# A change to a kernel

A Trainium2 kernel in Tile. Each change is traced through the code before it is run; then its result is given, and at the end why.

## The inputs

From the reference program:

~~~python
D_MODEL = 1024
BATCH = 1
SEQ = 512
DEPTH = 2
HEAD_DIM = 64
N_SB_HEADS = 12
SB_WIDTH = N_SB_HEADS * HEAD_DIM
N_MEM_HEADS = 4
MEM_WIDTH = N_MEM_HEADS * HEAD_DIM
MEM_TOKENS = 256
MIX_WIDTH = SB_WIDTH + MEM_WIDTH
POOL_WINDOWS = (2, 4, 8, 16)
N_POOL_GROUPS = len(POOL_WINDOWS)
POOL_WIDTH = SB_WIDTH
POOL_GROUP = POOL_WIDTH // N_POOL_GROUPS
D_FF = -(-8 * D_MODEL // (3 * 256)) * 256
SB_BLOCK = 128
N_A_LAYERS = DEPTH // 2
N_B_LAYERS = DEPTH - N_A_LAYERS
EPS = 1e-6
kernel_name = "yoco_pool_stickbreak_hybrid"
_drawn_inputs = setup_inputs
def setup_inputs(seed: int = 0) -> dict:
    key = jax.random.key(seed)
    ks = jax.random.split(key, 24)
    f32 = jnp.float32
    out_gain = (2.0 * DEPTH) ** -0.5
    def w(k, shape, fan_in, gain=1.0):
        return jax.random.normal(k, shape, f32) * (gain * fan_in ** -0.5)
    def g(k, shape):
        return 1.0 + 0.05 * jax.random.normal(k, shape, f32)
    na, nb = N_A_LAYERS, N_B_LAYERS
    return {
        "x": jax.random.normal(ks[0], (BATCH, SEQ, D_MODEL), f32),
        "mem": jax.random.normal(ks[1], (BATCH, MEM_TOKENS, D_MODEL), f32),
        "mem_norm": g(ks[2], (D_MODEL,)),
        "a_norm_mix": g(ks[3], (na, D_MODEL)),
        "a_w_in": w(ks[4], (na, D_MODEL, MIX_WIDTH), D_MODEL),
        "a_w_group": w(ks[5], (na, N_POOL_GROUPS, POOL_GROUP, POOL_GROUP), POOL_GROUP),
        "a_scale": g(ks[6], (na, POOL_WIDTH)),
        "a_w_mem_kv": w(ks[7], (na, D_MODEL, 2 * MEM_WIDTH), D_MODEL),
        "a_w_out": w(ks[8], (na, MIX_WIDTH, D_MODEL), MIX_WIDTH, out_gain),
        "a_norm_ffn": g(ks[9], (na, D_MODEL)),
        "a_w_gu": w(ks[10], (na, D_MODEL, 2 * D_FF), D_MODEL),
        "a_w_down": w(ks[11], (na, D_FF, D_MODEL), D_FF, out_gain),
        "kv_norm": g(ks[12], (D_MODEL,)),
        "w_kv": w(ks[13], (D_MODEL, 2 * SB_WIDTH), D_MODEL),
        "b_norm_mix": g(ks[14], (nb, D_MODEL)),
        "b_w_q": w(ks[15], (nb, D_MODEL, MIX_WIDTH), D_MODEL),
        "b_w_mem_kv": w(ks[16], (nb, D_MODEL, 2 * MEM_WIDTH), D_MODEL),
        "b_w_out": w(ks[17], (nb, MIX_WIDTH, D_MODEL), MIX_WIDTH, out_gain),
        "b_norm_ffn": g(ks[18], (nb, D_MODEL)),
        "b_w_gu": w(ks[19], (nb, D_MODEL, 2 * D_FF), D_MODEL),
        "b_w_down": w(ks[20], (nb, D_FF, D_MODEL), D_FF, out_gain),
        "final_norm": g(ks[21], (D_MODEL,)),
    }
def setup_inputs(seed=0):
    import zlib
    import numpy as np
    out = dict(_drawn_inputs(seed))
    spreads = {}
    factors = {'mem_norm': 8.0,
     'a_norm_mix': 3.14,
     'a_scale': 2.838,
     'a_norm_ffn': 2.81,
     'kv_norm': 4.167,
     'b_norm_mix': 8.0,
     'b_norm_ffn': 3.206}
    for name, (base, spread) in spreads.items():
        noise = np.random.default_rng([zlib.crc32(name.encode()), seed]).standard_normal(out[name].shape)
        drawn = base * np.exp(spread * noise) if base else spread * noise
        out[name] = __import__('jax').numpy.asarray(drawn.astype(out[name].dtype))
    for name, factor in factors.items():
        out[name] = (out[name] * factor).astype(out[name].dtype)
    return out
~~~

## The kernel

This version passes the check below. Parts that the changes do not touch are left out, as marked.

~~~python
from contextlib import ExitStack
import numpy as np
import concourse.bass as bass
import concourse.tile as tile
from concourse import mybir
from concourse.masks import make_identity
from concourse._compat import with_exitstack
F32 = mybir.dt.float32
F32R = mybir.dt.float32r
AF = mybir.ActivationFunctionType
ALU = mybir.AluOpType
AX = mybir.AxisListType
PSUM = bass.MemoryType.PSUM
P = 128
S = 512
D = 1024
KD = D // P
# ... lines 18 to 38 stand in the diff
    "ev": "tb kf om ob qf qkf memraw",
    "ss": "ssq",
    "rb": "rb",
}.items():
    for _n in _names.split():
        TAG_OF[_n] = _tag
QKV_GROUPS = [
    [("q", 6), ("q", 7)],
    [("k", 0), ("q", 0), ("k", 1), ("q", 1)],
    [("k", 2), ("q", 2), ("k", 3), ("q", 3)],
# ... lines 49 to 56 stand in the diff
        nc = self.nc
# ... lines 58 to 64 stand in the diff
        nc.scalar.dma_start(self.gains, a["gains"])
        self.ident = self.const.tile([P, P], F32, name="ident")
        make_identity(nc, self.ident)
        self.ones = self.const.tile([P, 1], F32, name="ones")
# ... lines 69 to 74 stand in the diff
        tag = TAG_OF[name]
        return self.tp.tile([P, cols], dtype, tag=tag, name=name, bufs=SLOTS[tag])
    def small(self, name, cols):
        return self.tp.tile([P, 4], F32, tag=name, name=name, bufs=4)[:, :cols]
    def ps(self, name, tag="at"):
        return self.pp.tile([P, S], F32, tag=tag, name=name, bufs=NACC if tag == "acc" else 8 - NACC)
    def any_ps(self, name):
        self.turn = (self.turn + 1) % 8
        return self.ps(name, "acc" if self.turn < NACC else "at")
    def gain(self, g, k):
# ... lines 85 to 103 stand in the diff
        else:
            for c0, c1, g in gains:
                nc.scalar.activation(wh[:, c0:c1], w[:, c0:c1], AF.Copy, scale=self.gain(g, k))
                nc.vector.scalar_tensor_tensor(
                    out=wl[:, c0:c1], in0=w[:, c0:c1], scalar=self.gain(g, k),
                    in1=wh.bitcast(F32)[:, c0:c1], op0=ALU.mult, op1=ALU.subtract)
        return wh, wl
    def split(self, src, name="sp"):
        cols = src.shape[-1]
        h = self.t(name + "h", F32R, cols)
        lo = self.t(name + "l", F32R, cols)
        self.nc.scalar.copy(h, src)
        self.nc.vector.tensor_tensor(out=lo, in0=src, in1=h.bitcast(F32), op=ALU.subtract)
        return h, lo
    def mm3(self, ps, wh, wl, xh, xl, first, last):
        mm = self.nc.tensor.matmul
        mm(ps, wh, xh, start=first, stop=False)
        mm(ps, wh, xl, start=False, stop=False)
        mm(ps, wl, xh, start=False, stop=last)
    def stat_add(self, st, src, eng):
        nc = self.nc
        first = "acc" not in st
        sq = self.t("ssq" if first else "sq", F32, src.shape[-1])
        nc.scalar.activation(sq, src, AF.Square)
        if first:
# ... lines 129 to 167 stand in the diff
            yield ps
    def xr(self, k):
        return self.xh[k], self.xl[k]
# ... lines 171 to 186 stand in the diff
                    u1 = self.t("u1")
# ... lines 188 to 244 stand in the diff
        nc.vector.scalar_tensor_tensor(
            out=v[:, :, 64:128], in0=src, scalar=rs, in1=v.bitcast(F32)[:, :, 0:64], op0=ALU.mult, op1=ALU.subtract)
        return v
    def transpose_block(self, blocks, q0):
        nc = self.nc
        tp = self.ps("tp")
        for i, blk in enumerate(blocks):
            nc.tensor.transpose(tp[:, i * P:(i + 1) * P], blk, self.ident)
        return self.split(tp[:, :len(blocks) * P], "at")
    def finish_head(self, av, o, r):
# ... lines 255 to 261 stand in the diff
        z = self.ps("zm")
        for i in range(2):
            t = 2 * pr + i
            nc.tensor.matmul(z[:, i * M:(i + 1) * M], qs[:, t * P:(t + 1) * P], kh, start=True, stop=False)
# ... lines 266 to 283 stand in the diff
        d0 = qb * P
        z = self.ps("zs")
        q = qs[:, d0:end]
# ... lines 287 to 294 stand in the diff
                                channel_multiplier=1, compare_op=ALU.is_gt, fill=0.0)
        it = self.t("it")
        nc.vector.tensor_tensor_scan(out=it[:, :end][:, ::-1], data0=nb[:, :end][:, ::-1],
                                     data1=nb[:, :end][:, ::-1], initial=1.0, op0=ALU.mult, op1=ALU.bypass)
        nc.vector.tensor_tensor(out=be[:, :end - 1], in0=be[:, :end - 1], in1=it[:, 1:end], op=ALU.mult)
        return be
    def heads(self, nh, nu, lag, ready, weights, nkb, blocks, v, vready, done):
        wts, avs, ats = {}, {}, {}
        q = []
        def weigh(h, i):
            while not ready(h):
                yield
            wts[h, i] = weights(h, i)
        def turn(h, kb):
            ats[h, kb] = self.transpose_block(blocks(wts, h, kb), kb)
        def apply(h, kb):
# ... lines 311 to 322 left out
        for s in range(total):
# ... lines 324 to 334 left out
            yield
def weave(main, *sides, n=1.0):
    last, due = None, 0.0
    for last in main:
        due += n
        while due >= 1.0:
            due -= 1.0
            for side in sides:
                if next(side, 0) != 0:
                    break
    return last
def drain(g):
    for _ in g:
        pass
@with_exitstack
def trunk_kernel(ctx: ExitStack, tc: tile.TileContext, a, out):
# ... lines 351 to 377 stand in the diff
            if h % 2 == 0:
                o[h // 2] = net.t("om")
            net.finish_head(av, o[h // 2], (h % 2) * 64)
            if h % 2:
# ... lines 382 to 441 stand in the diff
                    net.mm3(ps[o], wh[:, b], wl[:, b], ph[3 * sg + i], pl[3 * sg + i],
                            i == ins[o][0], i == ins[o][-1])
            yield
        for o in range(3):
            n = 3 * sg + o
            h, lo = net.t("mixh", F32R), net.t("mixl", F32R)
            nc.scalar.activation(h, ps[o], AF.Copy, scale=net.ascale(n))
            nc.vector.scalar_tensor_tensor(out=lo, in0=ps[o], scalar=net.ascale(n), in1=h.bitcast(F32),
# ... lines 450 to 464 stand in the diff
        h, lo = net.split(m2, "mem")
        for i in range(2):
            b = slice(i * M, (i + 1) * M)
# ... lines 468 to 491 stand in the diff
                    next(ma)
                ps = next(g)
                next(ma, None)
        for ps in g:
            pass
        for i in range(4):
            n = 4 * ng + i
            x[n] = net.old_x(n, ps[i])
            net.new_x(n, x[n])
            net.stat_add(st, x[n], nc.gpsimd)
    st = net.ffn("a", G_AFFN, x, st)
    qst, kst = [None] * 16, [None] * 12
    qm = [None] * 4
    box = {}
    vt = {}
# ... lines 507 to 543 stand in the diff
        def done(h, av):
            if h % 2 == 0:
                o[h // 2] = net.t("ob")
            net.finish_head(av, o[h // 2], (h % 2) * 64)
            if h % 2:
                mh[h // 2], ml[h // 2] = net.split(o[h // 2], "mix")
# ... lines 550 to 567 stand in the diff
                    next(att)
                ps = next(g)
        for ps in g:
            pass
        for i in range(4):
            n = 4 * ng + i
            x[n] = net.old_x(n, ps[i])
            net.new_x(n, x[n])
            net.stat_add(st, x[n], nc.gpsimd)
    net.ffn("b", G_BFFN, x, st, final=True)
def _feature_major(x):
    x = np.asarray(x)[0]
    return np.ascontiguousarray(x.T.reshape(-1, P, x.shape[0]).transpose(1, 0, 2))
def _chunks(bricks, cb=2):
    b = np.stack(bricks)
    n, p, c = b.shape
    return np.ascontiguousarray(b.reshape(n // cb, cb, p, c).transpose(0, 2, 1, 3))
def _rows(w, k):
    return w[k * P:(k + 1) * P]
def _by_k(w, cols, ks=None):
    ks = range(w.shape[0] // P) if ks is None else ks
    return [_rows(w, k)[:, cols] for k in ks]
def kernel(**inputs):
# ... lines 591 to 593 left out
    arr = {"x": _feature_major(w["x"]), "mem": _feature_major(w["mem"])}
    gains = [w["mem_norm"], w["a_norm_mix"][0], w["a_norm_ffn"][0], w["kv_norm"], w["b_norm_mix"][0],
             w["b_norm_ffn"][0], w["final_norm"], w["a_scale"][0]]
    arr["gains"] = np.ascontiguousarray(np.concatenate([g.reshape(-1, P).T for g in gains], axis=1))
    halves = [slice(0, 512), slice(512, 1024)]
    cols = [np.concatenate([np.arange(n * P, (n + 1) * P) for n in ns]) for ns in IN_GROUPS]
    arr["a_in"] = _chunks([b for c in cols for b in _by_k(w["a_w_in"][0], c)])
    arr["a_out"] = _chunks([b for c in halves for b in _by_k(w["a_w_out"][0], c, A_ORDER)])
    arr["b_out"] = _chunks([b for c in halves for b in _by_k(w["b_w_out"][0], c, B_ORDER)])
    for l in "ab":
        arr[f"{l}_mem"] = _chunks(_by_k(w[f"{l}_w_mem_kv"][0], slice(0, 512)))
        gu, dn = w[f"{l}_w_gu"][0], w[f"{l}_w_down"][0]
        bl = []
        for j in range(0, NJ, 2):
            cols = np.concatenate([np.arange(c, c + P) for c in (j * P, FF + j * P, (j + 1) * P, FF + (j + 1) * P)])
# ... lines 609 to 628 stand in the diff
    for k, v in arr.items():
# ... lines 630 to 636 stand in the diff
    return np.ascontiguousarray(y.transpose(1, 0, 2).reshape(D, S).T)[None]
~~~

## The check

Each version is built for the chip and then run in the instruction-level simulator with its race detector on. The run must end, and the outputs must be finite and agree with the reference within bounds. A version can fail by a data race, a semaphore race, a deadlock, NaN or inf, wrong values, a read of memory that it has not written, or a refusal by the build. The simulator fills memory that was never written with NaN and refuses most reads of bytes that still belong to an earlier tile. Tile gives a tile its slot at its first write; tiles of one tag take their slots in the order in which the code first writes them, while other ready work may be reordered; a deadlock over slots is found when the kernel is built.

## Change 1, to the kernel above

~~~diff
--- before.py
+++ after.py
@@ -18,21 +18,26 @@
 M = 256
 FF = 2816
 NJ = FF // P
-PARTS = [(0, 8), (8, 16), (16, 22)]
+PARTS = {
+    "a": [((0, 8), [(0, 8)]), ((8, 16), [(8, 16)]), ((16, 22), [(16, 22)])],
+    "b": [((0, 8), [(0, 8)]), ((8, 16), [(8, 16)]), ((16, 22), [(16, 18)])],
+}
+LAST = (18, 22)
 EPS = 1e-6
 SCALE = 0.125
 G_MEM, G_AMIX, G_AFFN, G_KV, G_BMIX, G_BFFN, G_FIN = range(7)
 WINDOWS = (2, 4, 8, 16)
-IN_GROUPS = [(3, 4, 5, 6), (0, 1, 2, 7)]
-A_ORDER = (3, 4, 5, 6, 0, 1, 2, 7)
+IN_GROUPS = [(6, 7, 4, 5), (0, 1, 2, 3)]
+A_ORDER = (0, 1, 2, 3, 4, 5, 6, 7)
 B_ORDER = (6, 7, 0, 1, 2, 3, 4, 5)
 NRAW = 4
-SLOTS = {"xs": 16, "hm": 22, "kq": 16, "wt": 8, "nb": 4, "at": 4, "ev": 4, "ss": 2, "rb": 3}
+SLOTS = {"xs": 16, "hm": 16, "kq": 8, "v": 8, "k2": 6, "hl": 2, "wt": 8, "nb": 3, "at": 4, "ev": 3, "ss": 1, "rb": 3}
 TAG_OF = {}
 for _tag, _names in {
     "xs": "xh xl",
-    "hm": "hh hl mixh mixl memh meml khl v4",
-    "kq": "xin x qs kh kl pph ppl",
+    "hm": "hh hl mixh mixl memh meml v4_a_mem",
+    "kq": "xin qs khl_a_mem",
+    "v": "vs khl_b_mem v4_b_mem",
     "wt": "pt be u s pf sg",
     "nb": "nb it g1 u1 sq bc o",
     "at": "ath atl",
@@ -49,8 +54,37 @@
     [("k", 4), ("q", 4), ("k", 5), ("q", 5)],
 ]
 NACC = 4
-RA = (1.0, 1.0, 1.0)
-B_PLAN = [(("g", 0), 0), (("g", 1), 1), (("v", 0), 1), (("g", 2), 1.4), (("g", 3), 1.4), (("v", 1), 1)]
+AHEAD = 2
+WARM = 20
+RA = (0.6, 1.0, 1.0, 1.0)
+B_PLAN = [(("g", 0), 0), (("g", 1), 1), (("v", 0), 0.6), (("g", 2), 1.2), (("v", 1), 0.6), (("g", 3), 1.2), (("v", 2), 0.6)]
+def _plan():
+    k8 = list(range(KD))
+    def ffn(l, g):
+        out = []
+        for (j0, j1), downs in PARTS[l]:
+            for _ in range(j0, j1, 2):
+                out.append((f"{l}_gu", k8, [(0, 512, g)]))
+            for d0, d1 in downs:
+                out += [(f"{l}_down", list(range(d0, d1)), None)] * 2
+        if l == "b":
+            out.append(("b_last", list(range(*LAST)) * 2, None))
+        return out
+    def qk(gi):
+        return f"b_qk{gi}", k8, [(i * P, (i + 1) * P, G_KV if t == "k" else G_BMIX)
+                                 for i, (t, _) in enumerate(QKV_GROUPS[gi])]
+    plan = []
+    for l in "ab":
+        plan += [("a_in", k8, [(0, 512, G_AMIX)]), (f"{l}_mem", k8, [(0, 512, G_MEM)])]
+    plan += [("a_group", list(range(6)), None)]
+    plan += [("a_out", k8, None)] * 2
+    plan += ffn("a", G_AFFN)
+    for (t, i), _ in B_PLAN:
+        plan.append((f"b_v{i}", k8, [(0, 256, G_KV)]) if t == "v" else qk(i))
+    plan += [("b_out", k8, None)] * 2
+    plan += ffn("b", G_BFFN)
+    return plan
+PLAN = _plan()
 class Net:
     def __init__(self, ctx, tc, a, out):
         self.ctx, self.tc, self.nc, self.a, self.out = ctx, tc, tc.nc, a, out
@@ -58,7 +92,6 @@
         self.const = ctx.enter_context(tc.tile_pool(name="const", bufs=1))
         self.wp = ctx.enter_context(tc.tile_pool(name="wp", bufs=4))
         self.tp = ctx.enter_context(tc.tile_pool(name="tp", bufs=1))
-        self.vp = ctx.enter_context(tc.tile_pool(name="vp", bufs=4))
         self.pp = ctx.enter_context(tc.tile_pool(name="pp", bufs=1, space=PSUM))
         self.turn = 0
         self.gains = self.const.tile([P, 7 * KD + 6], F32, name="gains")
@@ -69,6 +102,10 @@
         nc.gpsimd.memset(self.ones, 1.0)
         self.mhalf = self.const.tile([P, 4], F32, name="mhalf")
         nc.gpsimd.memset(self.mhalf, -0.5)
+        warm = self.ps("warm")
+        for i in range(WARM):
+            nc.tensor.transpose(warm[:, (i % 4) * P:(i % 4 + 1) * P], self.ident, self.ident)
+        self.feed, self.ahead = self.bricks(), []
         self.xh = [None] * KD
         self.xl = [None] * KD
     def t(self, name, dtype=F32, cols=S):
@@ -85,19 +122,41 @@
         return self.gains[:, g * KD + k:g * KD + k + 1]
     def ascale(self, n):
         return self.gains[:, 7 * KD + n:7 * KD + n + 1]
-    def stream(self, name):
-        w = self.a[name]
-        nch, _, cb, cols = w.shape
-        for c in range(nch):
-            t = self.wp.tile([P, cb, cols], F32, tag="wraw", name=f"wr_{name}_{c}", bufs=NRAW)
-            self.nc.sync.dma_start(t, w[c])
-            for b in range(cb):
-                yield t[:, b, :]
-    def wsplit(self, w, k, gains=None):
+    def bricks(self):
+        at, chunk = {}, {}
+        for name, ks, gains in PLAN:
+            w = self.a[name]
+            _, _, cb, cols = w.shape
+            for k in ks:
+                i = at.get(name, 0)
+                at[name] = i + 1
+                c, b = divmod(i, cb)
+                if b == 0:
+                    t = self.wp.tile([P, cb, cols], F32, tag="wraw", name=f"wr_{name}_{c}", bufs=NRAW)
+                    if i == 0 and name == "a_in":
+                        for j in range(cb):
+                            self.nc.sync.dma_start(t[:, j, :], w[c, :, j, :])
+                    else:
+                        self.nc.sync.dma_start(t, w[c])
+                    chunk[name] = t
+                yield name, self.wsplit(chunk[name][:, b, :], k, gains, name == "b_last")
+    def next_brick(self, name):
+        while len(self.ahead) <= AHEAD:
+            nxt = next(self.feed, None)
+            if nxt is None:
+                break
+            self.ahead.append(nxt)
+        got, parts = self.ahead.pop(0)
+        assert got == name
+        return parts
+    def wsplit(self, w, k, gains=None, stays=False):
         nc = self.nc
         cols = w.shape[-1]
-        wh = self.wp.tile([P, cols], F32R, tag="wh", name="wh", bufs=4)
-        wl = self.wp.tile([P, cols], F32R, tag="wl", name="wl", bufs=4)
+        if stays:
+            wh, wl = self.t("xh", F32R), self.t("xl", F32R)
+        else:
+            wh = self.wp.tile([P, cols], F32R, tag="wh", name="wh", bufs=4)
+            wl = self.wp.tile([P, cols], F32R, tag="wl", name="wl", bufs=4)
         if gains is None:
             nc.scalar.copy(wh, w)
             nc.vector.tensor_tensor(out=wl, in0=w, in1=wh.bitcast(F32), op=ALU.subtract)
@@ -129,39 +188,56 @@
             st["acc"] = sq
         else:
             eng.tensor_tensor(out=st["acc"], in0=st["acc"], in1=sq, op=ALU.add)
-    def stat_end(self, st):
-        nc = self.nc
-        acc = st["acc"]
-        width = acc.shape[-1]
+    def stat_rs(self, st, more=()):
+        nc = self.nc
+        sums = [st["acc"], *more]
+        width = sums[0].shape[-1]
         nt = width // P
         ps = self.ps("ps_ss")
         for t in range(nt):
-            nc.tensor.matmul(ps[:, t:t + 1], acc[:, t * P:(t + 1) * P], self.ones, start=True, stop=True)
+            for i, acc in enumerate(sums):
+                nc.tensor.matmul(ps[:, t:t + 1], acc[:, t * P:(t + 1) * P], self.ones, start=i == 0,
+                                 stop=i == len(sums) - 1)
         var = self.small("var", nt)
         nc.vector.tensor_scalar(out=var, in0=ps[:, :nt], scalar1=1.0 / D, scalar2=EPS, op0=ALU.mult, op1=ALU.add)
         rs = self.small("rs", nt)
         nc.gpsimd.tensor_tensor(out=rs, in0=var, in1=self.mhalf[:, :nt], op=ALU.pow)
         bc = self.t("bc", F32, width)
         nc.vector.tensor_copy(bc.rearrange("p (t f) -> p t f", t=nt), rs.unsqueeze(2).broadcast_to([P, nt, P]))
+        st["bc"] = bc
+        return rs
+    def stat_rb(self, st, in_psum=False):
+        nc = self.nc
+        bc = st["bc"]
+        width = bc.shape[-1]
         pb = self.ps("ps_bc")
-        for t in range(nt):
+        for t in range(width // P):
             nc.tensor.transpose(pb[:, t * P:(t + 1) * P], bc[:, t * P:(t + 1) * P], self.ident)
+        if in_psum:
+            return pb[:, :width]
         rb = self.t("rb", F32, width)
         nc.scalar.copy(rb, pb[:, :width])
-        return rs, rb
+        return rb
+    def scales(self, rs):
+        sp, sn = self.small("sp", 4), self.small("sn", 4)
+        self.nc.vector.tensor_scalar(out=sp, in0=rs, scalar1=SCALE, scalar2=None, op0=ALU.mult)
+        self.nc.vector.tensor_scalar(out=sn, in0=rs, scalar1=-SCALE, scalar2=None, op0=ALU.mult)
+        return sp, sn
     def new_x(self, n, src):
         self.xh[n], self.xl[n] = self.split(src, "x")
     def old_x(self, n, src):
         nc = self.nc
-        x = self.t("x")
+        if n % 2 == 0:
+            self.xpair = self.tp.tile([P, 2, S], F32, tag="k2", name="x", bufs=SLOTS["k2"])
+        x = self.xpair[:, n % 2, :]
         nc.vector.tensor_tensor(out=x, in0=src, in1=self.xh[n].bitcast(F32), op=ALU.add)
         nc.vector.tensor_tensor(out=x, in0=x, in1=self.xl[n].bitcast(F32), op=ALU.add)
         return x
-    def gemm(self, bricks, ks, rhs, nb, gains=None, alone=False):
+    def gemm(self, name, ks, rhs, nb, alone=False):
         ps = [self.any_ps("acc") if alone else self.ps("acc", "acc") for _ in range(nb)]
         for i, k in enumerate(ks):
-            wh, wl = self.wsplit(next(bricks), k, gains)
             xh, xl = rhs(k)
+            wh, wl = self.next_brick(name)
             for n in range(nb):
                 b = slice(n * P, (n + 1) * P)
                 self.mm3(ps[n], wh[:, b], wl[:, b], xh, xl, i == 0, i == len(ks) - 1)
@@ -171,16 +247,15 @@
     def ffn(self, name, gidx, x, st, final=False):
         nc = self.nc
         rb = None
-        gu = self.stream(f"{name}_gu")
-        dn = self.stream(f"{name}_down")
         nst = {}
-        for pi, (j0, j1) in enumerate(PARTS):
-            end = pi == len(PARTS) - 1
-            hs = []
+        hs = {}
+        for pi, ((j0, j1), downs) in enumerate(PARTS[name]):
             for j in range(j0, j1, 2):
-                for ps in self.gemm(gu, range(KD), self.xr, 4, [(0, 512, gidx)], True):
-                    if rb is None:
-                        rb = self.stat_end(st)[1]
+                for k, ps in enumerate(self.gemm(f"{name}_gu", range(KD), self.xr, 4, True)):
+                    if rb is None and k == 3:
+                        self.stat_rs(st)
+                    if rb is None and k == 6:
+                        rb = self.stat_rb(st)
                 for i in range(2):
                     g1 = self.t("g1")
                     nc.vector.tensor_tensor(out=g1, in0=ps[2 * i], in1=rb, op=ALU.mult)
@@ -188,57 +263,82 @@
                     nc.vector.tensor_tensor(out=u1, in0=ps[2 * i + 1], in1=rb, op=ALU.mult)
                     sg = self.t("sg")
                     nc.scalar.activation(sg, g1, AF.Sigmoid)
-                    nc.gpsimd.tensor_tensor(out=u1, in0=g1, in1=u1, op=ALU.mult)
+                    nc.vector.tensor_tensor(out=u1, in0=g1, in1=u1, op=ALU.mult)
                     nc.vector.tensor_tensor(out=u1, in0=u1, in1=sg, op=ALU.mult)
-                    hs.append(self.split(u1, "h"))
-            for ng in range(2):
-                for ps in self.gemm(dn, range(j1 - j0), lambda k: hs[k], 4, None, True):
-                    pass
-                for i in range(4):
-                    n = 4 * ng + i
-                    nc.vector.tensor_tensor(out=x[n], in0=ps[i], in1=x[n], op=ALU.add)
-                    if end:
-                        if not final:
+                    hs[j + i] = self.split(u1, "h")
+            for d0, d1 in downs:
+                end = d1 == NJ
+                for ng in range(2):
+                    for ps in self.gemm(f"{name}_down", range(d0, d1), lambda k: hs[k], 4, True):
+                        pass
+                    for i in range(4):
+                        n = 4 * ng + i
+                        nc.vector.tensor_tensor(out=x[n], in0=ps[i], in1=x[n], op=ALU.add)
+                        if end:
                             self.new_x(n, x[n])
-                        self.stat_add(nst, x[n], nc.vector if final else nc.gpsimd)
+                            self.stat_add(nst, x[n], nc.vector)
         if final:
-            rb = self.stat_end(nst)[1]
+            self.finish(hs, x)
+        return nst
+    def finish(self, hs, x):
+        nc = self.nc
+        ks = range(*LAST)
+        w = [[self.next_brick("b_last") for _ in ks] for _ in range(2)]
+        for th in range(2):
+            tok = slice(th * M, (th + 1) * M)
+            st, tail = {}, []
             for n in range(KD):
-                o = self.t("o")
-                nc.vector.scalar_tensor_tensor(
-                    out=o, in0=x[n], scalar=self.gain(G_FIN, n), in1=rb, op0=ALU.mult, op1=ALU.mult)
-                nc.sync.dma_start(self.out[:, n, :], o)
-        return nst
-    def stack_q(self, qf):
-        nc = self.nc
+                ps = self.any_ps("last")[:, :M]
+                b = slice((n % 4) * P, (n % 4 + 1) * P)
+                for i, k in enumerate(ks):
+                    wh, wl = w[n // 4][i]
+                    self.mm3(ps, wh[:, b], wl[:, b], hs[k][0][:, tok], hs[k][1][:, tok], i == 0, i == len(ks) - 1)
+                nc.vector.tensor_tensor(out=x[n][:, tok], in0=ps, in1=x[n][:, tok], op=ALU.add)
+                if n < KD - 1:
+                    self.stat_add(st, x[n][:, tok], nc.vector)
+                else:
+                    self.stat_add(tail_st := {}, x[n][:, tok], nc.vector)
+                    tail.append(tail_st["acc"])
+            self.stat_rs(st, tail)
+            rb = self.stat_rb(st, True)
+            for n in range(0, KD, 2):
+                o = self.tp.tile([P, 2, M], F32, tag="nb", name="o", bufs=SLOTS["nb"])
+                for i in range(2):
+                    nc.vector.scalar_tensor_tensor(
+                        out=o[:, i, :], in0=x[n + i][:, tok], scalar=self.gain(G_FIN, n + i), in1=rb,
+                        op0=ALU.mult, op1=ALU.mult)
+                nc.sync.dma_start(self.out[:, n:n + 2, tok], o)
+    def two(self, src, tag="hl"):
+        n = src.shape[-1]
+        hl = self.tp.tile([P, 2, n], F32R, tag=tag, name="hl", bufs=SLOTS[tag])
+        self.nc.scalar.copy(hl[:, 0, :], src)
+        self.nc.vector.tensor_tensor(out=hl[:, 1, :], in0=src, in1=hl.bitcast(F32)[:, 0, :], op=ALU.subtract)
+        return hl
+    def stack_q(self, src):
+        hl = self.two(src)
         out = []
         for par in range(2):
-            r, o = par * 64, 64 - par * 64
             t = self.t("qs", F32R)
-            nc.scalar.copy(t[r:r + 64], qf[r:r + 64])
-            nc.vector.tensor_tensor(out=t[o:o + 64], in0=qf[r:r + 64], in1=t.bitcast(F32)[r:r + 64], op=ALU.subtract)
+            for i in range(2):
+                self.nc.sync.dma_start(t.bitcast(F32)[64 * i:64 * i + 64], hl.bitcast(F32)[64 * par:64 * par + 64, i, :])
             out.append(t)
         return out
-    def dup_k(self, kf):
-        nc = self.nc
+    def dup_k(self, kf, name=None):
+        hl = self.two(kf)
         n = kf.shape[-1]
         out = []
         for par in range(2):
-            r, o = par * 64, 64 - par * 64
             if n == S:
-                h, lo = self.t("kh", F32R), self.t("kl", F32R)
+                t = self.tp.tile([P, 2, S], F32R, tag="k2", name="k2", bufs=SLOTS["k2"])
             else:
-                hl = self.t("khl", F32R)
-                h, lo = hl[:, :n], hl[:, n:]
-            nc.scalar.copy(h[r:r + 64], kf[r:r + 64])
-            nc.scalar.copy(h[o:o + 64], kf[r:r + 64])
-            nc.vector.tensor_tensor(out=lo[r:r + 64], in0=kf[r:r + 64], in1=h.bitcast(F32)[r:r + 64], op=ALU.subtract)
-            nc.scalar.copy(lo[o:o + 64], lo.bitcast(F32)[r:r + 64])
-            out.append((h, lo))
+                t = self.t(name, F32R).rearrange("p (i n) -> p i n", i=2)
+            for i in range(2):
+                self.nc.sync.dma_start(t.bitcast(F32)[64 * i:64 * i + 64], hl.bitcast(F32)[64 * par:64 * par + 64])
+            out.append((t[:, 0, :], t[:, 1, :]))
         return out
-    def stack_v(self, ps, nh, rs):
-        nc = self.nc
-        v = self.t("v4", F32R) if nh == 4 else self.vp.tile([P, nh * P], F32R, tag="v", name="v")
+    def stack_v(self, ps, nh, rs, name):
+        nc = self.nc
+        v = self.t(name, F32R)
         v = v.rearrange("p (h d) -> p h d", h=nh)
         src = ps.rearrange("p (h d) -> p h d", h=nh)
         nc.scalar.activation(v[:, :, 0:64], src, AF.Copy, scale=rs)
@@ -255,7 +355,7 @@
         tb = self.t("tb")
         self.nc.scalar.copy(tb[0:64], av[64:128])
         self.nc.vector.tensor_tensor(out=o[r:r + 64], in0=av[0:64], in1=tb[0:64], op=ALU.add)
-    def mem_weights(self, qs, kd, pr):
+    def mem_weights(self, qs, kd, pr, sp, sn):
         nc = self.nc
         kh, kl = kd
         pt = self.t("pt")
@@ -266,18 +366,18 @@
             nc.tensor.matmul(z[:, i * M:(i + 1) * M], qs[:, t * P:(t + 1) * P], kl, start=False, stop=True)
         mx = self.small("mx", 2)
         nc.vector.tensor_reduce(out=mx, in_=z.rearrange("p (a m) -> p a m", a=2), axis=AX.X, op=ALU.max)
-        nc.vector.tensor_scalar(out=mx, in0=mx, scalar1=-SCALE, scalar2=None, op0=ALU.mult)
+        nc.vector.tensor_tensor(out=mx, in0=mx, in1=sn[:, 2 * pr:2 * pr + 2], op=ALU.mult)
         sm = self.small("sm", 2)
         for i in range(2):
             b = slice(i * M, (i + 1) * M)
-            nc.scalar.activation(pt[:, b], z[:, b], AF.Exp, scale=SCALE, bias=mx[:, i:i + 1],
+            nc.scalar.activation(pt[:, b], z[:, b], AF.Exp, scale=sp[:, 2 * pr + i:2 * pr + i + 1], bias=mx[:, i:i + 1],
                                  accum_out=sm[:, i:i + 1])
         nc.vector.reciprocal(sm, sm)
         for i in range(2):
             b = slice(i * M, (i + 1) * M)
-            nc.vector.tensor_scalar(out=pt[:, b], in0=pt[:, b], scalar1=sm[:, i:i + 1], scalar2=None, op0=ALU.mult)
+            nc.scalar.activation(pt[:, b], pt[:, b], AF.Copy, scale=sm[:, i:i + 1])
         return pt
-    def sb_weights(self, qs, kd, qb):
+    def sb_weights(self, qs, kd, qb, sp, sn):
         nc = self.nc
         kh, kl = kd
         end = (qb + 1) * P
@@ -287,8 +387,8 @@
         nc.tensor.matmul(z[:, :end], q, kh[:, :end], start=True, stop=False)
         nc.tensor.matmul(z[:, :end], q, kl[:, :end], start=False, stop=True)
         be, nb = self.t("be"), self.t("nb")
-        nc.scalar.activation(nb[:, :end], z[:, :end], AF.Sigmoid, scale=-SCALE)
-        nc.scalar.activation(be[:, :end], z[:, :end], AF.Sigmoid, scale=SCALE)
+        nc.scalar.activation(nb[:, :end], z[:, :end], AF.Sigmoid, scale=sn[:, qb:qb + 1])
+        nc.scalar.activation(be[:, :end], z[:, :end], AF.Sigmoid, scale=sp[:, qb:qb + 1])
         nc.gpsimd.affine_select(out=nb[:, d0:end], in_=nb[:, d0:end], pattern=[[-1, P]], base=0,
                                 channel_multiplier=1, compare_op=ALU.is_gt, fill=1.0)
         nc.gpsimd.affine_select(out=be[:, d0:end], in_=be[:, d0:end], pattern=[[-1, P]], base=0,
@@ -351,27 +451,26 @@
     nc = tc.nc
     net = Net(ctx, tc, a, out)
     def mem_kv(name, mh, ml, rs, rb, res):
-        bricks = net.stream(name)
-        pk = [net.ps("acck", "acc") for _ in range(2)]
-        pv = [net.ps("accv", "acc") for _ in range(2)]
+        pk = net.ps("acck", "acc").rearrange("p (n m) -> p n m", n=2)
+        pv = net.ps("accv", "acc").rearrange("p (n m) -> p n m", n=2)
         for k in range(KD):
-            wh, wl = net.wsplit(next(bricks), k, [(0, 512, G_MEM)])
+            wh, wl = net.next_brick(name)
             for n in range(2):
                 b = slice(n * P, (n + 1) * P)
-                net.mm3(pk[n][:, :M], wh[:, b], wl[:, b], mh[k], ml[k], k == 0, k == KD - 1)
+                net.mm3(pk[:, n, :], wh[:, b], wl[:, b], mh[k], ml[k], k == 0, k == KD - 1)
             for m in range(2):
                 b = slice(m * P, (m + 1) * P)
-                net.mm3(pv[m][:, :M], mh[k][:, b], ml[k][:, b], wh[:, M:], wl[:, M:], k == 0, k == KD - 1)
+                net.mm3(pv[:, m, :], mh[k][:, b], ml[k][:, b], wh[:, M:], wl[:, M:], k == 0, k == KD - 1)
             yield
         kd = []
         for n in range(2):
             kf = net.t("kf", F32, M)
-            nc.vector.tensor_tensor(out=kf, in0=pk[n][:, :M], in1=rb(), op=ALU.mult)
-            kd += net.dup_k(kf)
-        v = [net.stack_v(pv[m][:, :M], 4, rs()[:, m:m + 1]) for m in range(2)]
+            nc.vector.tensor_tensor(out=kf, in0=pk[:, n, :], in1=rb(), op=ALU.mult)
+            kd += net.dup_k(kf, "khl_" + name)
+        v = [net.stack_v(pv[:, m, :], 4, rs()[:, m:m + 1], "v4_" + name) for m in range(2)]
         res.append((kd, v))
         yield
-    def mem_attn(qs, kv, mh, ml):
+    def mem_attn(qs, kv, mh, ml, scales):
         kd, v = kv
         o = {}
         def done(h, av):
@@ -382,60 +481,52 @@
                 mh[6 + h // 2], ml[6 + h // 2] = net.split(o[h // 2], "mix")
         def blocks(w, h, kb):
             return [w[h, t // 2][:, (t % 2) * M + kb * P:(t % 2) * M + (kb + 1) * P] for t in range(4)]
-        return net.heads(4, 2, 3, lambda h: qs[h] is not None, lambda h, i: net.mem_weights(qs[h], kd[h], i),
+        return net.heads(4, 2, 3, lambda h: qs[h] is not None, lambda h, i: net.mem_weights(qs[h], kd[h], i, *scales()),
                          2, blocks, lambda h, kb: v[kb][:, h, :], lambda h: True, done)
     mh, ml = [None] * KD, [None] * KD
     mix = lambda k: (mh[k], ml[k])
     st = {}
     def load_x(k):
-        x = net.t("xin")
-        nc.sync.dma_start(x, a["x"][:, k, :])
+        x = xin.pop(k)
         net.new_x(k, x)
-        net.stat_add(st, x, nc.gpsimd)
-        return net.xr(k)
+        return net.xr(k), x
     inv = net.const.tile([P, 16], F32, name="inv")
     nc.gpsimd.iota(inv, pattern=[[1, 16]], base=1, channel_multiplier=0, allow_small_or_imprecise_dtypes=True)
     nc.vector.reciprocal(inv, inv)
-    win = net.stream("a_in")
     rb = None
     ph, pl = [None] * 6, [None] * 6
     qs = [None] * 4
-    def pool_tile(n, ps):
+    def evac_u(ps):
         u = net.t("u")
         nc.vector.tensor_tensor(out=u, in0=ps, in1=rb, op=ALU.mult)
+        return u
+    def pool_tile(n, u):
+        pf = net.t("pf")
+        sm = net.t("s")
         rows = {}
         for half in range(2):
             rows.setdefault((n * P + half * 64) // 192, []).append(half)
-        cur, sh = u, 1
-        pf = net.t("pf")
-        for gi, w in enumerate(WINDOWS):
-            need = [h for g, hs in rows.items() if g >= gi for h in hs]
-            if not need:
-                break
-            r0, r1 = min(need) * 64, (max(need) + 1) * 64
-            nx = net.t("s")
-            eng = nc.gpsimd if gi % 2 else nc.vector
-            eng.tensor_tensor(out=nx[r0:r1, sh:], in0=cur[r0:r1, sh:], in1=cur[r0:r1, :S - sh], op=ALU.add)
-            nc.vector.tensor_copy(nx[r0:r1, :sh], cur[r0:r1, :sh])
-            if gi in rows:
-                q0, q1 = min(rows[gi]) * 64, (max(rows[gi]) + 1) * 64
-                e = w - 1
-                nc.vector.scalar_tensor_tensor(out=pf[q0:q1, e:], in0=nx[q0:q1, e:], scalar=1.0 / w, in1=u[q0:q1, e:],
-                                               op0=ALU.mult, op1=ALU.subtract)
-                nc.vector.tensor_tensor(out=pf[q0:q1, :e], in0=nx[q0:q1, :e], in1=inv[q0:q1, :e], op=ALU.mult)
-                nc.vector.tensor_tensor(out=pf[q0:q1, :e], in0=pf[q0:q1, :e], in1=u[q0:q1, :e], op=ALU.subtract)
-            cur, sh = nx, w
-        ph[n], pl[n] = net.split(pf, "pp")
+        for g, halves in rows.items():
+            w = WINDOWS[g]
+            r = slice(min(halves) * 64, (max(halves) + 1) * 64)
+            nc.vector.tensor_tensor_scan(out=sm[r, :w], data0=u[r, :w], data1=u[r, :w], initial=0.0,
+                                         op0=ALU.add, op1=ALU.bypass)
+            nc.vector.tensor_tensor_scan(out=sm[r, w:], data0=u[r, w:], data1=u[r, :S - w], initial=sm[r, w - 1:w],
+                                         op0=ALU.add, op1=ALU.subtract)
+            e = w - 1
+            nc.vector.scalar_tensor_tensor(out=pf[r, e:], in0=sm[r, e:], scalar=1.0 / w, in1=u[r, e:],
+                                           op0=ALU.mult, op1=ALU.subtract)
+            nc.vector.tensor_tensor(out=pf[r, :e], in0=sm[r, :e], in1=inv[r, :e], op=ALU.mult)
+            nc.vector.tensor_tensor(out=pf[r, :e], in0=pf[r, :e], in1=u[r, :e], op=ALU.subtract)
+        hl = net.two(pf, "k2")
+        ph[n], pl[n] = hl[:, 0, :], hl[:, 1, :]
     def mem_q(n, ps):
-        qf = net.t("qf")
-        nc.vector.tensor_tensor(out=qf, in0=ps, in1=rb, op=ALU.mult)
-        qs[2 * n], qs[2 * n + 1] = net.stack_q(qf)
-    wg = net.stream("a_group")
+        qs[2 * n], qs[2 * n + 1] = net.stack_q(ps)
     def group(sg):
         ps = [net.ps("accg", "acc") for _ in range(3)]
         ins = {0: (0, 1), 1: (0, 1, 2), 2: (1, 2)}
         for i in range(3):
-            wh, wl = net.wsplit(next(wg), 0)
+            wh, wl = net.next_brick("a_group")
             for o in range(3):
                 if i in ins[o]:
                     b = slice(o * P, (o + 1) * P)
@@ -450,15 +541,21 @@
                                            op0=ALU.mult, op1=ALU.subtract)
             mh[n], ml[n] = h, lo
         yield
-    for ps in net.gemm(win, range(KD), load_x, 4, [(0, 512, G_AMIX)]):
-        pass
-    rb = net.stat_end(st)[1]
-    mem_q(0, ps[3])
-    for i in range(3):
-        pool_tile(3 + i, ps[i])
+    xs, xin = {}, {}
+    def fetch_x(k):
+        xin[k] = net.t("xin")
+        nc.sync.dma_start(xin[k], a["x"][:, k, :])
+    fetch_x(0)
+    def x_at(k):
+        if k < 4:
+            for i in range(4) if k == 3 else (0,):
+                fetch_x(k + 1 + i)
+        for i in range(k, KD if k == 4 else k + 1):
+            if i not in xs:
+                xs[i], xin[i] = load_x(i)
+        return xs[k]
     memh, meml = [], []
     mst, kvs = {}, []
-    mq = {}
     def load_mem(k):
         m2 = net.t("memraw")
         nc.sync.dma_start(m2.rearrange("p (k m) -> p k m", k=2), a["mem"][:, k:k + 2, :])
@@ -468,24 +565,45 @@
             memh.append(h[:, b])
             meml.append(lo[:, b])
             net.stat_add(mst, m2[:, b], nc.gpsimd)
-    for k, ps in enumerate(net.gemm(win, range(KD), net.xr, 4, [(0, 512, G_AMIX)])):
+    def pool_tiles(ns, us):
+        for n, u in zip(ns, us):
+            pool_tile(n, u)
+            yield
+    for k, ps in enumerate(net.gemm("a_in", range(KD), x_at, 4, True)):
+        for i in (k,) if k < 4 else range(4, KD) if k == 4 else ():
+            net.stat_add(st, xin.pop(i), nc.gpsimd)
+        if k % 2 and k > 1:
+            load_mem(k - 3)
+        if k == 5:
+            rs = net.stat_rs(st)
+            sc = net.scales(rs)
+        if k == 7:
+            rb = net.stat_rb(st)
+    us = [evac_u(ps[i]) for i in (2, 3)]
+    for i in range(2):
+        mem_q(i, ps[i])
+    load_mem(6)
+    pt = pool_tiles((4, 5), us)
+    for k, _ in enumerate(mem_kv("a_mem", memh, meml, lambda: mrs, lambda: mrb, kvs)):
+        if k == 2:
+            mrs = net.stat_rs(mst)
+        if k == 5:
+            mrb = net.stat_rb(mst)
         if k % 2:
-            load_mem(k - 1)
-    mem_q(1, ps[3])
-    for i in range(3):
-        pool_tile(i, ps[i])
-    for _ in mem_kv("a_mem", memh, meml, lambda: mq["rs"], lambda: mq["rb"], kvs):
-        if not mq:
-            mq["rs"], mq["rb"] = net.stat_end(mst)
-    ma = mem_attn(qs, kvs[0], mh, ml)
-    weave(mem_kv("b_mem", memh, meml, lambda: mq["rs"], lambda: mq["rb"], kvs), ma, n=RA[0])
-    weave(group(1), ma, n=RA[1])
+            next(pt, None)
+    drain(pt)
+    ma = mem_attn(qs, kvs[0], mh, ml, lambda: sc)
+    ps = weave(net.gemm("a_in", range(KD), net.xr, 4, True), ma, n=RA[0])
+    us = [evac_u(ps[i]) for i in range(4)]
+    pt = pool_tiles(range(4), us)
+    weave(mem_kv("b_mem", memh, meml, lambda: mrs, lambda: mrb, kvs), pt, ma, n=RA[1])
+    drain(pt)
     weave(group(0), ma, n=RA[2])
+    weave(group(1), ma, n=RA[3])
     st = {}
-    wo = net.stream("a_out")
     x = [None] * KD
     for ng in range(2):
-        g = net.gemm(wo, A_ORDER, mix, 4)
+        g = net.gemm("a_out", A_ORDER, mix, 4)
         if ng == 0:
             for k in A_ORDER:
                 while mh[k] is None:
@@ -507,37 +625,33 @@
     mh, ml = [None] * KD, [None] * KD
     def qkv(gi):
         tiles = QKV_GROUPS[gi]
-        gains = []
-        for i, (t, _) in enumerate(tiles):
-            g = G_KV if t == "k" else G_BMIX
-            if gains and gains[-1][2] == g:
-                gains[-1] = (gains[-1][0], (i + 1) * P, g)
-            else:
-                gains.append((i * P, (i + 1) * P, g))
-        for ps in net.gemm(net.stream(f"b_qk{gi}"), range(KD), net.xr, len(tiles), gains):
-            if "rb" not in box:
-                box["rs"], box["rb"] = net.stat_end(st)
+        for k, ps in enumerate(net.gemm(f"b_qk{gi}", range(KD), net.xr, len(tiles), gi == 0)):
+            if gi == 0 and k == 4:
+                box["rs"] = net.stat_rs(st)
+                box["sc"] = net.scales(box["rs"])
+            if gi == 0 and k == 7:
+                box["rb"] = net.stat_rb(st)
             yield
         for i, (t, n) in enumerate(tiles):
-            f = net.t("qkf")
-            nc.vector.tensor_tensor(out=f, in0=ps[i], in1=box["rb"], op=ALU.mult)
             if t == "k":
+                f = net.t("qkf")
+                nc.vector.tensor_tensor(out=f, in0=ps[i], in1=box["rb"], op=ALU.mult)
                 kst[2 * n], kst[2 * n + 1] = net.dup_k(f)
             elif n < 6:
-                qst[2 * n], qst[2 * n + 1] = net.stack_q(f)
+                qst[2 * n], qst[2 * n + 1] = net.stack_q(ps[i])
             else:
-                qm[2 * n - 12], qm[2 * n - 11] = net.stack_q(f)
+                qm[2 * n - 12], qm[2 * n - 11] = net.stack_q(ps[i])
             yield
-    def vproj(half):
-        ps = [net.ps("accv", "acc") for _ in range(4)]
-        bricks = net.stream(f"b_v{half}")
+    def vproj(part):
+        ps = [net.ps("accv", "acc") for _ in range(2)]
+        ps = [ps[t // 2][:, (t % 2) * M:(t % 2 + 1) * M] for t in range(4)]
         for k in range(KD):
-            wh, wl = net.wsplit(next(bricks), k, [(0, 384, G_KV)])
+            wh, wl = net.next_brick(f"b_v{part}")
             for t in range(4):
                 b = slice(t * P, (t + 1) * P)
-                net.mm3(ps[t][:, :384], net.xh[k][:, b], net.xl[k][:, b], wh, wl, k == 0, k == KD - 1)
+                net.mm3(ps[t], net.xh[k][:, b], net.xl[k][:, b], wh, wl, k == 0, k == KD - 1)
             yield
-        vt[half] = [net.stack_v(ps[t][:, :384], 6, box["rs"][:, t:t + 1]) for t in range(4)]
+        vt[part] = [net.stack_v(ps[t], 4, box["rs"][:, t:t + 1], "vs") for t in range(4)]
         yield
     def attention():
         o = {}
@@ -550,18 +664,17 @@
         def blocks(w, h, kb):
             return [w[h, qb][:, kb * P:(kb + 1) * P] for qb in range(kb, 4)]
         return net.heads(12, 4, 5, lambda h: qst[h] is not None and kst[h] is not None,
-                         lambda h, i: net.sb_weights(qst[h], kst[h], i), 4, blocks,
-                         lambda h, kb: vt[h // 6][kb][:, h % 6, :], lambda h: h // 6 in vt, done)
+                         lambda h, i: net.sb_weights(qst[h], kst[h], i, *box["sc"]), 4, blocks,
+                         lambda h, kb: vt[h // 4][kb][:, h % 4, :], lambda h: h // 4 in vt, done)
     att = attention()
-    ma = mem_attn(qm, kvs[1], mh, ml)
+    ma = mem_attn(qm, kvs[1], mh, ml, lambda: box["sc"])
     for step, n in B_PLAN:
         g = vproj(step[1]) if step[0] == "v" else qkv(step[1])
         weave(g, ma, att, n=n)
     st = {}
-    wo = net.stream("b_out")
     x = [None] * KD
     for ng in range(2):
-        g = net.gemm(wo, B_ORDER, mix, 4)
+        g = net.gemm("b_out", B_ORDER, mix, 4)
         if ng == 0:
             for k in B_ORDER:
                 while mh[k] is None:
@@ -609,20 +722,23 @@
             bl += _by_k(gu, cols)
         arr[f"{l}_gu"] = _chunks(bl)
         bl = []
-        for j0, j1 in PARTS:
-            for c in halves:
-                bl += _by_k(dn, c, range(j0, j1))
+        for _, downs in PARTS[l]:
+            for d0, d1 in downs:
+                for c in halves:
+                    bl += _by_k(dn, c, range(d0, d1))
         arr[f"{l}_down"] = _chunks(bl)
+        if l == "b":
+            arr["b_last"] = _chunks([b for c in halves for b in _by_k(dn, c, range(*LAST))])
     grp = np.zeros((2, 3 * P, 3 * P), w["a_w_group"].dtype)
     for g in range(4):
         b = slice((g % 2) * 192, (g % 2 + 1) * 192)
         grp[g // 2, b, b] = w["a_w_group"][0, g]
-    arr["a_group"] = _chunks([grp[g, i * P:(i + 1) * P] for g in (1, 0) for i in range(3)], 3)
+    arr["a_group"] = _chunks([grp[g, i * P:(i + 1) * P] for g in (0, 1) for i in range(3)], 3)
     for gi, tiles in enumerate(QKV_GROUPS):
         mats = [(w["w_kv"] if t == "k" else w["b_w_q"][0])[:, n * P:(n + 1) * P] for t, n in tiles]
         arr[f"b_qk{gi}"] = _chunks(_by_k(np.concatenate(mats, axis=1), slice(None)))
-    for half in range(2):
-        arr[f"b_v{half}"] = _chunks(_by_k(w["w_kv"], slice(768 + 384 * half, 768 + 384 * (half + 1))))
+    for i in range(3):
+        arr[f"b_v{i}"] = _chunks(_by_k(w["w_kv"], slice(768 + M * i, 768 + M * (i + 1))), 4)
     nc = bacc.Bacc("TRN2", target_bir_lowering=False, num_devices=1)
     aps = {}
     feed = {}
@@ -630,7 +746,7 @@
         feed[f"in_{k}_dram"] = v
         aps[k] = nc.dram_tensor(f"in_{k}_dram", v.shape, mybir.dt.from_np(v.dtype), kind="ExternalInput").ap()
     out = nc.dram_tensor("out_0_dram", (P, KD, S), F32, kind="ExternalOutput").ap()
-    with tile.TileContext(nc) as tc:
+    with tile.TileContext(nc, schedule_with_timeline_sim=True) as tc:
         trunk_kernel(tc, aps, out)
     r = run_bass_kernel_spmd(nc, [feed], core_ids=[0])
     y = r.results[0]["out_0_dram"]
~~~

### Trace

1. The diff, hunk by hunk.
 - Constants: `PARTS` per layer, `LAST`, orders. `SLOTS` now has xs 16, hm 16, kq 8, v 8, k2 6, hl 2, wt 8, nb 3, at 4, ev 3, ss 1, rb 3.
 - `PLAN` fixes one global weight order.
 - `Net.__init__`: pool `vp` goes; warm-up transposes write a PSUM tile.
 - `bricks`/`next_brick`/`wsplit`: weights are split ahead; `b_last` goes to tag xs.
 - `stat_end` becomes `stat_rs` (with `more`) and `stat_rb`.
 - `old_x`: x in pairs under tag k2.
 - `ffn` and the new `finish`: the last down rows run in two token halves.
 - `two`, `stack_q`, `dup_k`: partition moves by DMA. `stack_v` takes a name.
 - Attention weights: per-token scales `sp`, `sn`.
 - Trunk: `pool_tile` by scans, new x and mem fetch order, new weaves.
 - `qkv`, `vproj`: three v parts. Host: matching layouts, timeline scheduling.

2. Weight order. The calls run a_in, a_mem, a_in, b_mem, group(0), group(1), a_out twice, ffn a, B_PLAN, b_out twice, ffn b. `PLAN` lists the same. `a_group` has `list(range(6))` with cb=3, two chunks, and the host stacks groups (0, 1). Matches, so `assert got == name` holds.

3. Do the look-ahead slots suffice? `next_brick` fills to three entries and pops one. When brick i is popped, brick i+2 is split; with `bufs=4` it takes brick i-2's slot, whose matmuls are already in the code. For `b_last`, 8 bricks need 16 xs tiles, and 16 hold `xh`/`xl`. The first is emitted when the third of the four (16, 18) down bricks is popped, after the last gu gemm. Layer b calls no `new_x` in `ffn`, because `end = d1 == NJ` sees 18, not 22. Closed.

4. SBUF sum in bytes. Tags: 32+32+16+16+24+8+16+6+8+6+2+6 = 172 KiB = 176128. wraw: 4 x 3 x 384 x 4 = 18432. wh and wl: 16384. Sum 210944. Constants padded to 32 B: 256+512+32+32+64 = 896. Small tags var, rs, sp, sn, mx, sm: 6 x 4 x 32 = 768. Total 212608 against 212992 (208 KiB), which the Trainium skill's SBUF page gives as approximately usable. It fits, by about 200 bytes; a small doubt remains.

5. Tags k2, kq and v in layer b. k2: g1 takes 4 and g2 needs 4 more out of 6. By g2's evacuation, v0 (9 x 0.6) and g2 (8 x 1.2) have advanced `att` by about 12 steps, so heads 0 to 2 have been weighed. kq: 4 `qm` plus 4 `qst` fill 8; `ma` has run in g1 before g2 needs more. v: 4 `khl_b_mem`, 2 `v4_b_mem`, then 4 `vs` after `ma`. The exact body of `heads` is left out, but no reader of an old tile needs the new one. No cycle appears.

6. Tag hm in layer a: memh/meml 8, v4_a_mem 2, mix 16. After b_mem the 8 are free; 2 + 14 = 16, and the last mix pair follows the matmuls that read `v4_a_mem`. Closed.

7. Scales: z has tokens on partitions, and `sp[:, qb:qb+1]` is the rs column of the same 128 tokens. The max is multiplied by `sn`, and rs is positive. Values agree.

8. Tag ss has one slot. Does `mst` collide with `st` in phase A? `load_mem(0)` at k=3 writes `ssq` for `mst` while `st["acc"]` lives until `stat_rs` at k=5. The sq of the second mem half holds one of three nb slots until the mst sum exists. x4 to x7 come before later mem tiles in tag nb and pass through the other two slots. The `stat_rs(st)` matmuls need no nb tile, so `st["acc"]` is released and the mst sum then starts. A delay, not a cycle.

9. Does `finish` hold two ss tiles at once? For n = 0 to 6, `self.stat_add(st, x[n][:, tok], nc.vector)`: at n=0 `first` is true, so `self.t("ssq" if first else "sq", ...)` takes the one slot, and `st["acc"]` is that tile. For n = 7, `self.stat_add(tail_st := {}, ...)`: the dict is empty, `first` is true again, and a second `ssq` is asked for. `TAG_OF["ssq"]` is "ss" and `bufs=SLOTS[tag]` is 1. So the tail's Square waits for release of `st["acc"]`.

10. What releases `st["acc"]`? Its last readers are in `stat_rs(st, tail)`: width 256, nt = 2, sums = [acc, tail]. The matmuls in code order are: t=0 acc (start), t=0 tail (stop), t=1 acc (start), t=1 tail (stop). All write one PSUM tile `ps`. Release of acc needs t=1 acc. That follows t=0 tail, which reads the tail, whose first write needs acc's slot: Square(tail) waits on release(acc), on matmul(t=1, acc), on matmul(t=0, tail), on Square(tail).

11. Could t=1 acc move ahead of t=0 tail? They write different columns of the same bank of one tile, so the question is whether an order edge exists. Tile's dependencies are bank-level, and two TensorE instructions in a bank keep queue order, so the edge stands and the cycle closes. If the move were made, matmul(t=1, acc) with start=True would clear the written bits over the whole bank, as the Trainium skill's PSUM page states. Then, by that page, t=0 tail would overwrite column 0 and lose seven of the eight tiles' squares: wrong values on a chip rather than a hang. Either way this version has no good outcome here.

12. Remaining places. `ps_bc` read straight from PSUM in `finish` is one PSUM input of a vector instruction with x in SBUF, legal. The `pool_tile` scans take `initial=sm[r, w-1:w]` from bytes written one instruction earlier. DMA moves in `stack_q` use dim 0 for partitions. None fails sooner.

13. Weighing: the two `ssq` tiles on one slot are certain on every schedule that keeps bank order, and are met while the kernel is built. The tight SBUF sum and a reordered bank are lesser possibilities. The forecast is a deadlock over the ss slot in `finish`.

Verdict before the run: it deadlocks (chance of passing: 4 in 100).

### Result

The version deadlocked.

~~~text
DeadlockException: Deadlock detected!
Tile ssq_10048 (needed by I-10049, InstActivation from kernel.py::186) is waiting for a slot of tag 'ss' of pool 'tp' (bufs=1); all of that tag's slots are held by ssq_9930.
If the tiles on a line above must be live at the same time, raise bufs= for their tag or give some of them another tag.
  line 749, in kernel: with tile.TileContext(nc, schedule_with_timeline_sim=True) as tc:
~~~

## Trying a fix

Steps 9 and 10 found it: tail tile `ssq_10048` (I-10049) waits for `ssq_9930`, with `bufs=1`. Step 4's space rules out a second slot; tag nb holds the tail. Separately, `pk`, `pv` and `vproj` restart accumulation in a bank whose other half is unfinished; only each bank's first group may.

~~~diff
--- before.py
+++ after.py
@@ -298,6 +298,7 @@
                     self.stat_add(st, x[n][:, tok], nc.vector)
                 else:
-                    self.stat_add(tail_st := {}, x[n][:, tok], nc.vector)
-                    tail.append(tail_st["acc"])
+                    sq = self.t("sq", F32, M)
+                    nc.scalar.activation(sq, x[n][:, tok], AF.Square)
+                    tail.append(sq)
             self.stat_rs(st, tail)
             rb = self.stat_rb(st, True)
@@ -458,8 +459,8 @@
             for n in range(2):
                 b = slice(n * P, (n + 1) * P)
-                net.mm3(pk[:, n, :], wh[:, b], wl[:, b], mh[k], ml[k], k == 0, k == KD - 1)
+                net.mm3(pk[:, n, :], wh[:, b], wl[:, b], mh[k], ml[k], k == 0 and n == 0, k == KD - 1)
             for m in range(2):
                 b = slice(m * P, (m + 1) * P)
-                net.mm3(pv[:, m, :], mh[k][:, b], ml[k][:, b], wh[:, M:], wl[:, M:], k == 0, k == KD - 1)
+                net.mm3(pv[:, m, :], mh[k][:, b], ml[k][:, b], wh[:, M:], wl[:, M:], k == 0 and m == 0, k == KD - 1)
             yield
         kd = []
@@ -650,5 +651,5 @@
             for t in range(4):
                 b = slice(t * P, (t + 1) * P)
-                net.mm3(ps[t], net.xh[k][:, b], net.xl[k][:, b], wh, wl, k == 0, k == KD - 1)
+                net.mm3(ps[t], net.xh[k][:, b], net.xl[k][:, b], wh, wl, k == 0 and t % 2 == 0, k == KD - 1)
             yield
         vt[part] = [net.stack_v(ps[t], 4, box["rs"][:, t:t + 1], "vs") for t in range(4)]
~~~

For its slot the tail waits only for earlier tiles in the three nb slots, and `bc` and `o` of its own half come after it, so the cycle is gone with no byte added. By the Trainium skill's PSUM page the first start clears the whole bank's bits, so the second half overwrites once and then adds. Risks are that bank rule in the simulator, the few bytes left in SBUF, and later faults that the deadlock hid. Chance of passing: 70 in 100.

The patched version stopped with an error in the simulator.

~~~text
RuntimeError: I-583: start=False matmul into acck_415 outside an open accumulation group in that PSUM bank (none started, already stopped, or the data belongs to another group): missing start=True?
~~~

### A second try, on top of the first

The build now passes, so the `ssq` deadlock is gone; the first patch's other half fell short. I-583 is a `start=False` matmul into `acck_415`, the packed `pk` tile, in which only n=0 kept a start. The simulator wants an accumulation group open in that PSUM bank. The change's own form, a start for each half, breaks the PSUM rule instead: n=1 clears the bank's bits while n=0 is unfinished, and n=0 at k=1 overwrites its k=0 sum. Interleaved groups that each start therefore cannot share a bank here. The lines to change are the packing of `pk`, `pv` and the v parts. Give each group its own bank and its own start: two and two tiles, or four, within `NACC = 4`.

~~~diff
--- before.py
+++ after.py
@@ -453,21 +453,21 @@
     net = Net(ctx, tc, a, out)
     def mem_kv(name, mh, ml, rs, rb, res):
-        pk = net.ps("acck", "acc").rearrange("p (n m) -> p n m", n=2)
-        pv = net.ps("accv", "acc").rearrange("p (n m) -> p n m", n=2)
+        pk = [net.ps("acck", "acc")[:, :M] for _ in range(2)]
+        pv = [net.ps("accv", "acc")[:, :M] for _ in range(2)]
         for k in range(KD):
             wh, wl = net.next_brick(name)
             for n in range(2):
                 b = slice(n * P, (n + 1) * P)
-                net.mm3(pk[:, n, :], wh[:, b], wl[:, b], mh[k], ml[k], k == 0 and n == 0, k == KD - 1)
+                net.mm3(pk[n], wh[:, b], wl[:, b], mh[k], ml[k], k == 0, k == KD - 1)
             for m in range(2):
                 b = slice(m * P, (m + 1) * P)
-                net.mm3(pv[:, m, :], mh[k][:, b], ml[k][:, b], wh[:, M:], wl[:, M:], k == 0 and m == 0, k == KD - 1)
+                net.mm3(pv[m], mh[k][:, b], ml[k][:, b], wh[:, M:], wl[:, M:], k == 0, k == KD - 1)
             yield
         kd = []
         for n in range(2):
             kf = net.t("kf", F32, M)
-            nc.vector.tensor_tensor(out=kf, in0=pk[:, n, :], in1=rb(), op=ALU.mult)
+            nc.vector.tensor_tensor(out=kf, in0=pk[n], in1=rb(), op=ALU.mult)
             kd += net.dup_k(kf, "khl_" + name)
-        v = [net.stack_v(pv[:, m, :], 4, rs()[:, m:m + 1], "v4_" + name) for m in range(2)]
+        v = [net.stack_v(pv[m], 4, rs()[:, m:m + 1], "v4_" + name) for m in range(2)]
         res.append((kd, v))
         yield
@@ -645,11 +645,10 @@
             yield
     def vproj(part):
-        ps = [net.ps("accv", "acc") for _ in range(2)]
-        ps = [ps[t // 2][:, (t % 2) * M:(t % 2 + 1) * M] for t in range(4)]
+        ps = [net.ps("accv", "acc")[:, :M] for _ in range(4)]
         for k in range(KD):
             wh, wl = net.next_brick(f"b_v{part}")
             for t in range(4):
                 b = slice(t * P, (t + 1) * P)
-                net.mm3(ps[t], net.xh[k][:, b], net.xl[k][:, b], wh, wl, k == 0 and t % 2 == 0, k == KD - 1)
+                net.mm3(ps[t], net.xh[k][:, b], net.xl[k][:, b], wh, wl, k == 0, k == KD - 1)
             yield
         vt[part] = [net.stack_v(ps[t], 4, box["rs"][:, t:t + 1], "vs") for t in range(4)]
~~~

Every interleaved group now opens with its own start in its own bank, as the kernel before the change had it. The four acc slots are just enough, and earlier acc tiles are evacuated in the code before these are written, so no slot cycle is expected. SBUF is unchanged. What remains is a fault of values or a race further on, which neither run has reached. Chance of passing: 77 in 100.

The patched version passed the check.

The run confirms that the patched version builds, ends and agrees within bounds; it was not run on a chip. The patch cures the deadlock, and it gives each interleaved sum its own bank. It gives up the change's packing of `pk`, `pv` and the v parts, which then take four `acc` tiles where the change took two. No run tested the `sq` hunk alone, or the change's own starts in the packed tiles.

## Why change 1 failed

Tiles that are live together need as many slots as there are of them; that rule comes from the message and the code. Before the change `stat_end` read one sum, so no matmul of the sum stood behind a read of a second `ssq`, and tag `ss` had two slots.

The PSUM page that step 11 cites gives the second rule: a start clears the written bits of its whole bank in the quadrants it writes. Two interleaved groups that both start there lose the first one's partial sum. Separate tiles protected them before. By that page one start, on the first matmul in the bank, would serve both halves on trn2; the simulator refused the first patch's form of it, which kept a `stop` for each half, at I-583. Which of the `pk` matmuls I-583 is remains open here: the message lists three possible cases and does not say which one held.

On a chip. The build stops while the instructions are being ordered, so no program exists and nothing reaches a chip.

The trace in hindsight. Steps 9 and 10 decided it. Step 5 rested on the left-out body of `heads`; step 11's "the edge stands" was an inference that the deadlock supports but the message does not print. The sum of step 4 recounts correctly, and the patched version, with the same `SLOTS`, shows that the tiles fit.

One fault was missed: in `mem_kv`, `pk[:, 0, :]` and `pk[:, 1, :]` share a bank and each starts at `k == 0`. The two halves of `pv`, and in `vproj` the two values of t that share each `accv` tile, have the same fault. The deadlock stopped the build before any run could show it, and no run used those starts as the change wrote them; the fault rests on the PSUM page.

To carry over. When a change adds a live tile to a tag whose slots are all held, list the last read of the tile that holds the slot, and check that nothing which that read must wait for needs the new tile. Where a change packs two interleaved accumulations into one bank, check which matmuls set `start` and which set `stop`, or give each group its own bank.
